# A change to a kernel

A Trainium2 kernel in Tile for eight cores. Each change is traced through the code before it is run; then its result is given, and at the end why.

## The inputs

From the reference program:

~~~python
D_MODEL = 1024
BATCH = 1
SEQ = 256
DEPTH = 1
MOBA_HEAD_DIM = 64
MOBA_HEADS = (D_MODEL // 2) // MOBA_HEAD_DIM
MOBA_WIDTH = MOBA_HEADS * MOBA_HEAD_DIM
MOBA_BLOCK = 256
MOBA_TOPK = 3
Q_BLOCK = 128
GLA_HEADS = 4
GLA_VAL_DIM = (D_MODEL // 2) // GLA_HEADS
GLA_KEY_DIM = GLA_VAL_DIM // 2
GLA_VWIDTH = GLA_HEADS * GLA_VAL_DIM
GLA_KWIDTH = GLA_HEADS * GLA_KEY_DIM
GLA_GATE_RANK = 16
GLA_GATE_TAU = 16.0
GLA_CHUNK = 64
MIX_WIDTH = MOBA_WIDTH + GLA_VWIDTH
IN_COLS = 3 * MOBA_WIDTH + 2 * GLA_KWIDTH + 2 * GLA_VWIDTH + GLA_GATE_RANK
D_FF = 256 * ((8 * D_MODEL // 3 + 255) // 256)
CONV_WIDTH = 3
ROPE_THETA = 10000.0
EPS = 1e-6
kernel_name = "hymba_moba_gla_convglu"
_drawn_inputs = setup_float32
def setup_float32(seed: int = 0) -> dict:
    key = jax.random.key(0)
    ks = jax.random.split(key, 16)
    f32 = jnp.float32
    D, L = D_MODEL, DEPTH
    nrm = lambda k, shape, fan: jax.random.normal(k, shape, f32) * (fan ** -0.5)
    return {
        "x": jax.random.normal(ks[0], (BATCH, SEQ, D), f32),
        "attn_norm_g": 1.0 + 0.02 * jax.random.normal(ks[1], (L, D), f32),
        "w_in": nrm(ks[2], (L, D, IN_COLS), D),
        "w_gate_up": nrm(ks[3], (L, GLA_GATE_RANK, GLA_KWIDTH), GLA_GATE_RANK),
        "b_gate": 0.1 * jax.random.normal(ks[4], (L, GLA_KWIDTH), f32),
        "gla_norm_g": 1.0 + 0.02 * jax.random.normal(ks[5], (L, GLA_HEADS, GLA_VAL_DIM), f32),
        "w_out": nrm(ks[6], (L, MIX_WIDTH, D), MIX_WIDTH),
        "ffn_norm_g": 1.0 + 0.02 * jax.random.normal(ks[7], (L, D), f32),
        "w_ffn_up": nrm(ks[8], (L, D, 2 * D_FF), D),
        "conv_w": nrm(ks[9], (L, CONV_WIDTH, 2 * D_FF), CONV_WIDTH),
        "conv_b": 0.02 * jax.random.normal(ks[10], (L, 2 * D_FF), f32),
        "w_ffn_down": nrm(ks[11], (L, D_FF, D), D_FF),
        "final_norm_g": 1.0 + 0.02 * jax.random.normal(ks[12], (D,), f32),
    }
def setup_float32(seed=0):
    import zlib
    import numpy as np
    out = dict(_drawn_inputs(seed))
    spreads = {}
    factors = {'attn_norm_g': 2.83,
     'b_gate': 3.184,
     'gla_norm_g': 6.462,
     'ffn_norm_g': 4.105,
     'conv_b': 4.192,
     'final_norm_g': 2.892}
    for name, (base, spread) in spreads.items():
        noise = np.random.default_rng([zlib.crc32(name.encode()), seed]).standard_normal(out[name].shape)
        drawn = base * np.exp(spread * noise) if base else spread * noise
        out[name] = __import__('jax').numpy.asarray(drawn.astype(out[name].dtype))
    for name, factor in factors.items():
        out[name] = (out[name] * factor).astype(out[name].dtype)
    return out
def setup_inputs():
    return {k: jnp.asarray(v).astype(jnp.bfloat16) for k, v in setup_float32(0).items()}
~~~

## The kernel

This version passes the check below.

~~~python
import contextlib
import numpy as np
import ml_dtypes
import concourse.bass as bass
from concourse import mybir
BF = mybir.dt.bfloat16
F32 = mybir.dt.float32
AF = mybir.ActivationFunctionType
OP = mybir.AluOpType
AX = mybir.AxisListType
RG = [list(range(8))]
S = 256
EPS = 1e-6
FT = [(0, 128), (128, 128), (256, 96)]
def input_shard_spec():
    ax = ("core_a", "core_b", "hbm")
    return {"w_out": (None, None, ax), "w_ffn_down": (None, ax, None)}
def _consts():
    bf = ml_dtypes.bfloat16
    p = np.arange(128)[:, None]
    pos = np.arange(S, dtype=np.float64)[None, :]
    ang = pos / (10000.0 ** ((p % 32) / 32.0))
    sel = [(4 * (p % 16) + q == np.arange(64)[None, :]).astype(np.float32) for q in range(4)]
    j = np.arange(64)[None, :]
    sel += [((p % 16 == j // 4) & (p // 16 == 2 * (j % 4) + c)).astype(np.float32) for c in range(2)]
    k = np.arange(64)
    blk = np.where(k[:, None] // 4 == k[None, :] // 4, 1.0 / 1024, 0.0).astype(np.float32)
    blk = np.concatenate([blk, np.zeros_like(blk)])
    return (np.concatenate([np.cos(ang), np.sin(ang)], 1).astype(bf),
            np.concatenate(sel, 1).astype(bf), blk)
def kernel(tc, ins, outs):
    nc = tc.nc
    dcs_np, sel_np, blk_np = _consts()
    dcs_d = nc.inline_tensor(dcs_np, name="c_dcs")
    sel_d = nc.inline_tensor(sel_np, name="c_sel")
    blk_d = nc.inline_tensor(blk_np, name="c_blk")
    pe, ve, ac, gp, sy = nc.tensor, nc.vector, nc.scalar, nc.gpsimd, nc.sync
    w_in = ins["w_in"][0].rearrange("(k p) c -> p k c", p=128)
    x_d = ins["x"][0]
    ET = mybir.EngineType
    with tc.sbuf_pool(name="sb", bufs=1) as P, tc.psum_pool(name="ps", bufs=1) as Q, \
            tc.manual_schedule(engines={ET.PE, ET.Activation, ET.DVE, ET.SP, ET.Pool}), contextlib.ExitStack() as stack:
        def sb(shape, dt, name):
            return P.tile(shape, dt, name=name)
        def ps(shape, dt, name, bank):
            return Q.tile(shape, dt, name=name, tag=f"b{bank}")
        xin = [sb([128, 1024], BF, f"x{i}") for i in range(2)]
        prm = sb([8, 128], BF, "prm")
        dcs = sb([128, 512], BF, "dcs")
        wA = sb([128, 8, 16], BF, "wA")
        wB = sb([128, 8, 2, 64], BF, "wB")
        wD = sb([128, 8, 2, 64], BF, "wD")
        wC = sb([128, 8, 4, 64], BF, "wC")
        gup = sb([128, 64], BF, "gup")
        bB = sb([128, 64], BF, "bB")
        gB = sb([128, 64], BF, "gB")
        sy.dma_start(out=xin[0][:], in_=x_d[0:128, :])
        pid = sy.partition_id()
        gpid = gp.partition_id()
        o64 = pid * 64
        hh = pid // 2
        oth = (hh * 4 + 1 - pid) * 64
        ac.dma_start(out=prm[:], in_=ins["attn_norm_g"][0].rearrange("(k p) -> k p", p=128))
        ac.dma_start(out=xin[1][:], in_=x_d[128:256, :])
        ac.preload_act_table_set("natural_log_exp_and_others")
        sy.dma_start(out=wA[:], in_=w_in[:, :, 3072:3088])
        sy.dma_start(out=wB[:, :, 0, :], in_=w_in[:, :, bass.ds(hh * 64 + 1536, 64)])
        sy.dma_start(out=gup[:], in_=ins["w_gate_up"][0][:, bass.ds(hh * 64, 64)].unsqueeze(0).to_broadcast([8, 16, 64]))
        sy.dma_start(out=wB[:, :, 1, :], in_=w_in[:, :, bass.ds(hh * 64 + 1792, 64)])
        sy.dma_start(out=bB[:], in_=ins["b_gate"][0, bass.ds(hh * 64, 64)].partition_broadcast(128))
        sy.dma_start(out=wD[:, :, 1, :], in_=w_in[:, :, bass.ds(o64 + 512, 64)])
        sy.dma_start(out=dcs[:], in_=dcs_d[:])
        sy.dma_start(out=wD[:, :, 0, :], in_=w_in[:, :, bass.ds(o64, 64)])
        sy.dma_start(out=wC[:, :, 0, :], in_=w_in[:, :, bass.ds(o64 + 2560, 64)])
        sy.dma_start(out=wC[:, :, 1, :], in_=w_in[:, :, bass.ds(o64 + 2048, 64)])
        sy.dma_start(out=wC[:, :, 2, :], in_=w_in[:, :, bass.ds(oth + 2048, 64)])
        sy.dma_start(out=wC[:, :, 3, :], in_=w_in[:, :, bass.ds(o64 + 1024, 64)])
        gcol = sb([128, 1], BF, "gcol")
        sy.dma_start(out=gB[:], in_=ins["gla_norm_g"].rearrange("o h d -> o (h d)")[0, bass.ds(o64, 64)].partition_broadcast(128))
        wO = sb([128, 8, 128], BF, "wO")
        wo_d = ins["w_out"][0].rearrange("(s r q) d -> s q r d", s=2, q=64)
        for s in range(2):
            sy.dma_start(out=wO[s * 64:(s + 1) * 64], in_=wo_d[s])
        sy.dma_start(out=gcol[:], in_=ins["ffn_norm_g"].rearrange("o d -> d o")[bass.ds(pid * 128, 128), :])
        cvr = sb([8, 352], BF, "cvr")
        sy.dma_start(out=cvr[0:6, :], in_=ins["conv_w"][0].rearrange("j (h c) -> (j h) c", h=2)[:, bass.ds(pid * 352, 352)])
        sy.dma_start(out=cvr[6:8, :], in_=ins["conv_b"].rearrange("o (h c) -> (o h) c", h=2)[:, bass.ds(pid * 352, 352)])
        wU = [sb([128, 4, 2, 352], BF, f"wU{k}") for k in range(2)]
        wu_d = ins["w_ffn_up"][0].rearrange("(k p) (h c) -> p k h c", p=128, h=2)
        def load_up(k, h, c0, c1):
            sy.dma_start(out=wU[k][:, :, h, c0:c1], in_=wu_d[:, k * 4:k * 4 + 4, h, bass.ds(pid * 352 + c0, c1 - c0)])
        for k in range(2):
            for h in range(2):
                load_up(k, h, 0, 256)
        load_up(0, 0, 256, 352)
        wF = sb([128, 3, 1024], BF, "wF")
        wf_d = ins["w_ffn_down"][0]
        sel = sb([128, 384], BF, "sel")
        blk = sb([128, 64], F32, "blk")
        fs = [sb([128, 1], F32, f"fs{a}") for a in range(2)]
        for f in fs:
            gp.memset(f[:], 0.0)
        fg = sb([64, 256], BF, "fg")
        one = sb([128, 128], BF, "one")
        ve.memset(one[:], 1.0)
        wrm = sb([128, 512], BF, "wrm")
        ve.memset(wrm[:], 0.0)
        eps = sb([128, 1], F32, "eps")
        ve.memset(eps[:], EPS)
        inv1k = sb([128, 1], BF, "inv1k")
        ve.memset(inv1k[:], 1.0 / 1024)
        m4 = sb([128, 4], F32, "m4")
        bd = sb([128, 4, 64], BF, "bd")
        wAT = sb([128, 128], BF, "wAT")
        wG = sb([128, 8, 64], BF, "wG")
        irs = sb([128, 2], F32, "irs")
        dr = sb([128, 2, 128], BF, "dr")
        q2 = sb([128, 256], BF, "q2")
        kr = sb([128, 256], BF, "kr")
        qh = sb([128, 4, 2, 32], BF, "qh")
        for t in (q2[64:128, :], kr[64:128, :], qh[0:64, :, 1, :], qh[64:128, :, 0, :]):
            ve.memset(t, 0.0)
        c18 = sb([128, 192], BF, "c18")
        ve.memset(c18[:], 0.125)
        ident = sb([128, 128], BF, "ident")
        U = sb([128, 128], BF, "U")
        Bm = sb([128, 128], BF, "Bm")
        Dm = sb([128, 128], BF, "Dm")
        mneg = sb([128, 128], BF, "mneg")
        kh = sb([128, 4, 256], BF, "kh")
        msk = sb([128, 2, 192], BF, "msk")
        hs = [sb([128, 2, 258], BF, f"hs{t}") for t in range(3)]
        xsl = sb([128, 2, 128], BF, "xsl")
        csR = sb([128, 2, 256], F32, "csR")
        R = sb([128, 256], F32, "R")
        gp.affine_select(ident[:], one[:], [[1, 128]], OP.is_equal, 0.0, base=0, channel_multiplier=-1)
        gp.affine_select(U[:], one[:], [[1, 128]], OP.is_ge, 0.0, base=0, channel_multiplier=-1)
        gp.affine_select(Bm[:], one[:], [[32, 4], [0, 32]], OP.is_ge, 0.0, base=15, channel_multiplier=-1)
        gp.tensor_tensor(Dm[:], U[:], Bm[:], OP.subtract)
        gp.affine_select(mneg[:], wrm[:, 0:128], [[-1, 128]], OP.is_ge, 1e30, base=0, channel_multiplier=1)
        for h in range(4):
            ve.memset(kh[:, h], 0.0)
        dup = [sb([128, 2, 64], BF, f"dup{i}") for i in range(2)]
        rot = sb([128, 2, 2, 32], BF, "rot")
        for i in range(2):
            gp.affine_select(dup[i][:], wrm[:, 0:128].rearrange("p (c n) -> p c n", c=2), [[0, 2], [-1, 64]], OP.not_equal, 1.0,
                             base=-64 * i, channel_multiplier=1)
        for c in range(2):
            gp.affine_select(rot[:, :, c, :], wrm[:, 0:64].rearrange("p (s n) -> p s n", s=2), [[-64, 2], [-1, 32]],
                             OP.not_equal, (-1.0, 1.0)[c], base=(-32, 0)[c], channel_multiplier=1)
        for r in range(2):
            gp.affine_select(msk[:, r, 0:128], c18[:, 0:128], [[64, 4], [1, 32]], OP.is_ge, 0.0, base=32 * r,
                             channel_multiplier=-1)
            gp.affine_select(msk[:, r, 128:192], c18[:, 0:64], [[64, 2], [1, 32]], OP.is_ge, 0.0, base=32 * r,
                             channel_multiplier=-1)
        for t in range(3):
            gp.memset(hs[t][:, :, 0:2], 0.0)
        def warm(n, bank):
            w = ps([128, 512], F32, f"wm{nc.next_id()}", bank)
            for _ in range(n):
                pe.matmul(w[:], lhsT=wrm[:, 0:128], rhs=wrm[:], start=True, stop=True)
        warm(4, 5)
        ss = sb([128, 2], F32, "ss")
        rs = sb([128, 2], F32, "rs")
        junk = sb([128, 1024], BF, "junk")
        xT = sb([128, 8, 256], BF, "xT")
        gat = sb([128, 8], F32, "gat")
        pg = ps([128, 8], BF, "pg", 7)
        pxT = [[ps([128, 4, 128], BF, f"pxT{i}{b}", ((0, 1), (3, 4))[i][b]) for b in range(2)] for i in range(2)]
        def ev(i, k0, k1):
            ve.tensor_tensor(xT[:, k0:k1, i * 128:(i + 1) * 128], pxT[i][k0 // 4][:, k0 % 4:k0 % 4 + k1 - k0, :],
                             gat[:, k0:k1].unsqueeze(2).to_broadcast([128, k1 - k0, 128]), OP.mult)
        ve.tensor_reduce(m4[:], ident[:].rearrange("p (m e r) -> p e m r", m=2, e=4), AX.XY, OP.add)
        gp.tensor_tensor(bd[:], gup[:].unsqueeze(1).to_broadcast([128, 4, 64]), m4[:].unsqueeze(2).to_broadcast([128, 4, 64]), OP.mult)
        pe.transpose(pg[:], prm[0:8, :], ident[0:8, 0:8])
        ve.tensor_copy(gat[:], pg[:])
        wap = ps([128, 128], BF, "wap", 6)
        for i in range(2):
            for k in range(8):
                pe.transpose(pxT[i][k // 4][:, k % 4, :], xin[i][:, k * 128:(k + 1) * 128], ident[:])
                if (i, k) == (1, 3):
                    pe.transpose(wap[:], wA[:].rearrange("p k r -> p (k r)"), ident[:])
            ac.activation(junk[:], xin[i][:], AF.Square, accum_out=ss[:, i:i + 1])
        ev(0, 0, 4)
        ev(0, 4, 6)
        ve.tensor_copy(wAT[:], wap[:])
        ev(0, 6, 8)
        ev(1, 0, 4)
        ev(1, 4, 8)
        wGp = [ps([128, 4, 64], F32, f"wGp{m}", (2, 5)[m]) for m in range(2)]
        for m in range(2):
            g = slice(64 * m, 64 * m + 64)
            pe.matmul(wGp[m][:].rearrange("p e c -> p (e c)"), lhsT=wAT[g, :], rhs=bd[g].rearrange("p e c -> p (e c)"), start=True, stop=True)
        lms = sb([128, 2], F32, "lms")
        rs16 = sb([128, 2], BF, "rs16")
        nrs = sb([128, 2], F32, "nrs")
        ac.activation(lms[:], ss[:], AF.Ln, bias=eps[:], scale=1.0 / 1024)
        ac.activation(rs16[:], lms[:], AF.Exp, scale=-0.5)
        ac.activation(irs[:], lms[:], AF.Exp, scale=0.5)
        ac.activation(rs[:], lms[:], AF.Exp, scale=-0.5)
        for m in range(2):
            ac.copy(wG[:, 4 * m:4 * m + 4, :], wGp[m][:])
        R_p = ps([128, 256], F32, "R_p", 7)
        for i in range(2):
            pe.matmul(R_p[:, i * 128:(i + 1) * 128], lhsT=rs16[:, i:i + 1].to_broadcast([128, 128]), rhs=ident[:], start=True, stop=True)
        ac.copy(R[:], R_p[:])
        for i in range(2):
            ve.tensor_scalar(dr[:, i, :], ident[:], irs[:, i:i + 1], None, OP.mult)
        qk = ps([128, 256], F32, "qk", 4)
        def proj(ks):
            for k in ks:
                pe.matmul(qk[:], lhsT=wD[:, k].rearrange("p s c -> p (s c)"), rhs=xT[:, k, :], start=(k == 0), stop=(k == 7))
        gqk = ps([128, 256], F32, "gqk", 3)
        def gproj(ks):
            for k in ks:
                pe.matmul(gqk[:], lhsT=wB[:, k].rearrange("p s c -> p (s c)"), rhs=xT[:, k, :], start=(k == 0), stop=(k == 7))
        za = sb([128, 2, 64], F32, "za")
        rc = sb([128, 2, 256], BF, "rc")
        ls = sb([128, 2, 2, 64], BF, "ls")
        gqs = sb([128, 256], BF, "gqs")
        rf = sb([128, 4], F32, "rf")
        qx = sb([128, 256], BF, "qx")
        kx = sb([128, 4, 256], BF, "kx")
        mx = sb([128, 2], F32, "mx")
        sm = sb([128, 2], F32, "sm")
        pr = sb([128, 384], BF, "pr")
        vn = sb([128, 2, 194], BF, "vn")
        gp.memset(vn[:, :, 192:193], 1.0)
        ex = sb([128, 2, 64], F32, "ex")
        gs = sb([128, 2, 64], F32, "gs")
        AT = sb([128, 6, 2, 32], BF, "AT")
        ATf = AT[:].rearrange("p j r t -> p (j r t)")
        osq = sb([128, 2, 128], BF, "osq")
        ors = sb([128, 2], F32, "ors")
        yn = sb([128, 2, 128], BF, "yn")
        yT = sb([128, 256], BF, "yT")
        pt = sb([128, 384], BF, "pt")
        hv = [slice(i * 128, (i + 1) * 128) for i in range(2)]
        Y = sb([128, 8, 256], BF, "Y")
        X1 = sb([128, 8, 256], BF, "X1")
        SSs = [sb([128, 8], F32, f"SS{i}") for i in range(2)]
        xr = sb([128, 2, 128], BF, "xr")
        drs = [sb([128, 1024], BF, f"drecv{a}") for a in range(2)]
        FGs = [sb([64, 8, 256], BF, f"FG{a}") for a in range(2)]
        cc = stack.enter_context(tc.collective(
            replica_groups=RG, shared_outs=[t[:] for t in (Y, X1, *SSs, xr, *drs, *FGs)], sems=19))
        ve.tensor_tensor(csR[:, 0], dcs[:, 0:256], R[:], OP.mult)
        gp.tensor_tensor(csR[:, 1], dcs[:, 256:512], R[:], OP.mult)
        zn = [ps([128, 64], F32, f"zn{i}", i) for i in range(2)]
        zm = sb([128, 2, 64], F32, "zm")
        def zproj(i, ks):
            for k in ks:
                pe.matmul(zn[i][:], lhsT=xT[:, k, i * 128:(i + 1) * 128], rhs=wG[:, k, :], start=(k == 0), stop=False)
        gproj(range(4))
        for i in range(2):
            zproj(i, range(8))
            pe.matmul(zn[i][:], lhsT=dr[:, i, :], rhs=bB[:], start=False, stop=True)
        gproj(range(4, 8))
        for i in range(2):
            ac.activation(za[:, i], zn[i][:], AF.Abs, scale=rs[:, i:i + 1])
            if i == 1:
                ve.tensor_tensor(gqs[:], gqk[:], R[:], OP.mult)
            ve.tensor_scalar(zm[:, i], zn[i][:], 0.0, rs[:, i:i + 1], OP.min, OP.mult)
        ac.activation(za[:], za[:], AF.Exp, scale=-1.0)
        ac.activation(za[:], za[:], AF.Ln, bias=1.0)
        ve.tensor_scalar(nrs[:], rs[:], -1.0, None, OP.mult)
        ve.tensor_scalar(lms[:], lms[:], -0.5, None, OP.mult)
        proj(range(5))
        gd = [ps([128, 256], F32, f"gd{s}", (0, 6)[s]) for s in range(2)]
        for s in (0, 1):
            pe.matmul(gd[s][:], lhsT=dup[s][:].rearrange("p c n -> p (c n)"), rhs=gqs[:], start=True, stop=True)
        proj(range(5, 8))
        gds = [sb([128, 256], BF, f"gds{s}") for s in range(2)]
        for s in (0, 1):
            ac.copy(gds[s][:], gd[s][:])
        for i in range(2):
            ve.tensor_tensor(ls[:, i], zm[:, i].unsqueeze(1).to_broadcast([128, 2, 64]),
                             za[:, i].unsqueeze(1).to_broadcast([128, 2, 64]), OP.subtract)
        for c in range(2):
            ve.tensor_tensor(rc[:, c], qk[:], csR[:, c], OP.mult)
        G = ps([128, 2, 256], F32, "G", 1)
        l0, l1 = [ls[:, i].rearrange("p c d -> p (c d)") for i in range(2)]
        pe.matmul(G[:, 0, 0:128], lhsT=l0, rhs=U[:], start=True, stop=True)
        pe.matmul(G[:, 0, 128:256], lhsT=l0, rhs=one[:], start=True, stop=False)
        pe.matmul(G[:, 0, 128:256], lhsT=l1, rhs=U[:], start=False, stop=True)
        pe.matmul(G[:, 1, 0:128], lhsT=l0, rhs=Dm[:], start=True, stop=True)
        pe.matmul(G[:, 1, 128:256], lhsT=l1, rhs=Dm[:], start=True, stop=True)
        r_p = ps([128, 2, 64], F32, "r_p", 7)
        for i in range(2):
            for k in range(8):
                pe.matmul(r_p[:, i], lhsT=xT[:, k, i * 128:(i + 1) * 128], rhs=wC[:, k, 0, :], start=(k == 0), stop=(k == 7))
        qkr = [ps([64, 256], F32, f"qkr{s}", (2, 5)[s]) for s in range(2)]
        for c in range(2):
            for s in (1, 0):
                pe.matmul(qkr[s][:], lhsT=ident[:, 64 * s:64 * s + 64] if c == 0 else rot[:, s].rearrange("p a n -> p (a n)"),
                          rhs=rc[:, c], start=(c == 0), stop=(c == 1))
        G4 = G[:, 0].rearrange("p (j r t) -> p j r t", j=4, r=2)
        for r in range(2):
            lo = slice(64 * r, 64 * r + 64)
            ac.activation(rf[lo, :], G4[lo, :, r, 15], AF.Copy, scale=1.0 / 16)
        ac.activation(qx[:], G[:, 1], AF.Exp, scale=1.0 / 16)
        def kexp(j):
            n = 64 * (j + 1)
            ac.activation(kx[:, j, 0:n], G[:, 0, 0:n], AF.Exp, bias=rf[:, j:j + 1], scale=-1.0 / 16)
        def khat(j):
            n = 64 * (j + 1)
            ve.tensor_tensor(kh[:, j, 0:n], gds[1][:, 0:n], kx[:, j, 0:n], OP.mult)
        sc = [ps([128, 128 * (i + 1)], F32, f"sc{i}", (4, 2)[i])[:] for i in range(2)]
        def smax(i):
            ve.tensor_reduce(mx[:, i:i + 1], sc[i][:], AX.X, OP.min)
        def sexp(i):
            ac.activation(pr[:, 128 * i:128 * (2 * i + 1)], sc[i][:], AF.Exp, bias=mx[:, i:i + 1], scale=-1.0)
        v_p = [ps([128, 192], F32, f"v_p{i}", (3, 5)[i]) for i in range(2)]
        def vproj(i, ks=range(8)):
            for k in ks:
                pe.matmul(v_p[i][:], lhsT=xT[:, k, i * 128:(i + 1) * 128],
                          rhs=wC[:, k].rearrange("p s c -> p (s c)")[:, 64:256], start=(k == 0), stop=(k == 7))
        pA = [ps([128, 192], F32, f"pA{r}", (0, 6)[r]) for r in range(2)]
        def gscore(jc):
            for j, c in jc:
                for r in range(2):
                    pe.matmul(pA[r][:, c * 32:(c + 1) * 32], lhsT=kh[:, j, 128 * (c // 4):128 * (c // 4) + 128],
                              rhs=qh[:, j, r, :], start=True, stop=True)
        def amask(c0, c1):
            for r in range(2):
                ve.tensor_tensor(AT[:, c0:c1, r, :], pA[r][:, c0 * 32:c1 * 32].rearrange("p (j t) -> p j t", t=32),
                                 msk[:, r, c0 * 32:c1 * 32].rearrange("p (j t) -> p j t", t=32), OP.mult)
        def gateexp(i):
            ac.activation(ex[:, i], r_p[:, i], AF.Exp, scale=nrs[:, i:i + 1])
        def vals(i, c0, c1):
            ve.tensor_tensor(vn[:, i, c0:c1], v_p[i][:, c0:c1], rs[:, i:i + 1].to_broadcast([128, c1 - c0]), OP.mult)
        oy = [ps([128, (193, 128)[i]], F32, f"oy{i}", (1, 7)[i]) for i in range(2)]
        def osquare(i):
            ac.activation(osq[:, i], oy[i][:, 0:128], AF.Square, accum_out=ors[:, i:i + 1])
        def ors_ln(i):
            ac.activation(ors[:, i:i + 1], ors[:, i:i + 1], AF.Ln, bias=eps[:], scale=1.0 / 128)
        def ors_exp(i):
            ac.activation(ors[:, i:i + 1], ors[:, i:i + 1], AF.Exp, bias=lms[:, i:i + 1], scale=-0.5)
        def ynat(i):
            ve.scalar_tensor_tensor(yn[:, i, 64:128], oy[i][:, 0:64], ors[:, i:i + 1], gs[:, i], OP.mult, OP.mult)
        def ymoba(i):
            ve.tensor_tensor(yn[:, i, 0:64], oy[i][:, 128:192], sm[:, i:i + 1].to_broadcast([128, 64]), OP.mult)
        kexp(0)
        kexp(1)
        for r in range(2):
            lo = slice(64 * r, 64 * r + 64)
            ve.tensor_tensor(qh[lo, :, r, :], *[t[lo, :].rearrange("p (j r t) -> p j r t", j=4, r=2)[:, :, r, :] for t in (gds[0], qx)], OP.mult)
        khat(0)
        khat(1)
        kexp(2)
        ac.copy(kr[0:64, :], qkr[1][:])
        ve.tensor_scalar(q2[0:64, :], qkr[0][:], -0.125, None, OP.mult)
        khat(2)
        kexp(3)
        vproj(0, range(2))
        gscore(((0, 0), (1, 1)))
        vproj(0, range(2, 4))
        amask(0, 2)
        khat(3)
        gateexp(0)
        gateexp(1)
        pe.matmul(sc[0], lhsT=ident[:], rhs=mneg[:], start=True, stop=False)
        pe.matmul(sc[1][:, 128:256], lhsT=ident[:], rhs=mneg[:], start=True, stop=False)
        pe.matmul(sc[0], lhsT=q2[:, 0:128], rhs=kr[:, 0:128], start=False, stop=True)
        pe.matmul(sc[1][:, 128:256], lhsT=q2[:, 128:256], rhs=kr[:, 128:256], start=False, stop=True)
        pe.matmul(sc[1][:, 0:128], lhsT=q2[:, 128:256], rhs=kr[:, 0:128], start=True, stop=True)
        vproj(0, range(4, 8))
        smax(0)
        smax(1)
        for i in range(2):
            ac.activation(ex[:, i], ex[:, i], AF.Ln, bias=1.0)
        gscore(((2, 2), (2, 4), (3, 3), (3, 5)))
        sexp(0)
        vals(0, 0, 128)
        vals(0, 128, 192)
        ac.activation(ex[:], ex[:], AF.Exp, scale=-1.0)
        sexp(1)
        vproj(1, range(3))
        pt_p = ps([128, 128], BF, "pt_p", 4)
        pe.transpose(pt_p[:], pr[:, 0:128], ident[:])
        pe.matmul(oy[0][:, 0:128], lhsT=ATf[:, 0:128], rhs=vn[:, 0, 0:128], start=True, stop=True)
        vproj(1, range(3, 7))
        ve.tensor_tensor(gs[:], r_p[:], gB[:].unsqueeze(1).to_broadcast([128, 2, 64]), OP.mult)
        for i in range(2):
            gp.tensor_copy(xsl[:, i, :], xin[i][:, bass.ds(gpid * 128, 128)])
        gp.tensor_tensor(gs[:], gs[:], ex[:], OP.mult)
        osquare(0)
        ors_ln(0)
        ors_exp(0)
        ve.tensor_copy(pt[:, 0:128], pt_p[:])
        pe.matmul(oy[0][:, 128:193], lhsT=pt[:, 0:128], rhs=vn[:, 0, 128:193], start=True, stop=True)
        vproj(1, range(7, 8))
        amask(2, 6)
        pt_q = ps([128, 256], BF, "pt_q", 2)
        for b in (1, 2):
            pe.transpose(pt_q[:, (b - 1) * 128:b * 128], pr[:, b * 128:(b + 1) * 128], ident[:])
        ac.copy(pt[:, 128:384], pt_q[:])
        ve.reciprocal(sm[:, 0:1], oy[0][:, 192:193])
        vals(1, 0, 128)
        ymoba(0)
        pe.matmul(oy[1][:], lhsT=ATf[:, 128:256], rhs=vn[:, 0, 0:128], start=True, stop=False)
        pe.matmul(oy[1][:], lhsT=ATf[:, 256:384], rhs=vn[:, 1, 0:128], start=False, stop=True)
        ynat(0)
        vals(1, 128, 192)
        osquare(1)
        ors_ln(1)
        ors_exp(1)
        yTp = ps([128, 256], BF, "yTp", 6)
        qv = [slice(q * 64, (q + 1) * 64) for q in range(4)]
        x1p = [ps([128, 64], F32, f"x1p{q}", (5, 1, 3)[q]) for q in range(3)]
        om1 = ps([128, 65], F32, "om1", 0)
        pe.transpose(yTp[:, hv[0]], yn[:, 0], ident[:])
        pe.matmul(om1[:], lhsT=pt[:, 128:256], rhs=vn[:, 0, 128:193], start=True, stop=False)
        pe.matmul(om1[:], lhsT=pt[:, 256:384], rhs=vn[:, 1, 128:193], start=False, stop=True)
        ve.tensor_copy(yT[:, hv[0]], yTp[:, hv[0]])
        ve.reciprocal(sm[:, 1:2], om1[:, 64:65])
        ve.tensor_tensor(yn[:, 1, 0:64], om1[:, 0:64], sm[:, 1:2].to_broadcast([128, 64]), OP.mult)
        ynat(1)
        warm(2, 2)
        for q in range(3):
            pe.matmul(x1p[q][:], lhsT=xsl[:, q // 2, :], rhs=ident[:, qv[q % 2]], start=True, stop=False)
        pe.transpose(yTp[:, hv[1]], yn[:, 1], ident[:])
        ve.tensor_copy(yT[:, hv[1]], yTp[:, hv[1]])
        ac.preload_act_table_set("abs_reciprocal_sqrt_and_small")
        gcf = sb([128, 1], F32, "gcf")
        def send(i, out, in_, **kw):
            n = cc.remote_dma_broadcast_einops(out, in_, remote_sem=cc.sems[i], **kw)
            cc.wait_inc(cc.sems[i], n, acquire=[out])
        for q in range(4):
            send((0, 9, 16, 17)[q], Y[:, :, qv[q]], yT[:, qv[q]], repeat="R p f -> S p R f")
        ve.tensor_copy(gcf[:], gcol[:])
        x1g = sb([128, 256], BF, "x1g")
        sqs = sb([128, 256], BF, "sqs")
        x1o = sb([128, 2, 8, 16], BF, "x1o")
        x1n = sb([128, 2, 128], BF, "x1n")
        ssp = ps([128, 2], F32, "ssp", 4)
        sso = [sb([128, 1], F32, f"sso{i}") for i in range(2)]
        def rowsq(i):
            pe.matmul(ssp[:, i:i + 1], lhsT=sqs[:, hv[i]], rhs=inv1k[:], start=True, stop=True)
            ve.tensor_copy(sso[i][:], ssp[:, i:i + 1])
        def outproj(q):
            for r in range(8):
                pe.matmul(x1p[q][:], lhsT=wO[:, r, :], rhs=Y[:, r, qv[q]], start=False, stop=(r == 7))
        def x1out(q):
            ve.tensor_tensor(x1g[:, qv[q]], x1p[q][:], gcf[:].to_broadcast([128, 64]), OP.mult)
            ac.activation(sqs[:, qv[q]], x1p[q][:], AF.Square)
        def x1own(q):
            ac.copy(x1o[:, :, 2 * q:2 * q + 2, :], x1p[q][:].rearrange("p (s a t) -> p a s t", a=2, t=16))
        for q in range(2):
            outproj(q)
            x1out(q)
        x1p.append(ps([128, 64], F32, "x1p3", 6))
        pe.matmul(x1p[3][:], lhsT=xsl[:, 1, :], rhs=ident[:, qv[1]], start=True, stop=False)
        cvT = sb([128, 3, 8], F32, "cvT")
        cvp = ps([128, 3, 8], BF, "cvp", 7)
        for t, (c0, cn) in enumerate(FT):
            pe.transpose(cvp[0:cn, t, :], cvr[:, c0:c0 + cn], ident[0:8, 0:8])
        ve.tensor_copy(cvT[:, 0:2, :], cvp[:, 0:2, :])
        ve.tensor_copy(cvT[0:96, 2, :], cvp[0:96, 2, :])
        def cv(t, j, h):
            cn = FT[t][1]
            return cvT[0:cn, t, j * 2 + h:j * 2 + h + 1]
        dg = sb([96, 2, 3, 96], BF, "dg")
        dg1 = sb([128, 3, 128], BF, "dg1")
        warm(1, 2)
        outproj(2)
        x1out(2)
        rowsq(0)
        outproj(3)
        x1out(3)
        ve.memset(wU[0][0:1, 0, 1, 256:257], 0.0)
        for k, h in ((0, 1), (1, 0), (1, 1)):
            load_up(k, h, 256, 352)
        for q in range(4):
            x1own(q)
        for i, sl in ((1, slice(0, 64)), (10, slice(64, 128)), (3, None), (2, hv[1])):
            if sl is None:
                send(i, SSs[0][:].unsqueeze(2), sso[0][:], repeat="R p f -> S p R f")
            else:
                send(i, X1[:, :, sl], x1g[:, sl], repeat="R p f -> S p R f")
        hT = [sb([128, 256], BF, f"hT{t}") for t in range(3)]
        hps = [[ps([128, 2, 128], F32, f"hp{t}{b}", (t, 6 - t)[b]) for b in range(2)] for t in range(2)]
        hp2 = [ps([128, 256], F32, f"hp2{h}", (2, 0)[h]) for h in range(2)]
        def hreg(t, h, lo, n):
            cn = FT[t][1]
            return hp2[h][0:cn, lo:lo + n] if t == 2 else hps[t][lo // 128][:, h, lo % 128:lo % 128 + n]
        def up(t, lo, n, hs_=(0, 1), ks=range(8)):
            c0, cn = FT[t]
            for h in hs_:
                for k in ks:
                    pe.matmul(hreg(t, h, lo, n), lhsT=wU[k // 4][:, k % 4, h, c0:c0 + cn], rhs=X1[:, k, lo:lo + n],
                              start=(k == 0), stop=(k == 7))
        up(0, 0, 64)
        up(0, 64, 64, (0,))
        rowsq(1)
        up(0, 64, 64, (1,))
        tot = [sb([128, 1], F32, f"tot{i}") for i in range(2)]
        def rsum(i):
            ve.tensor_reduce(tot[i][:], SSs[i][:], AX.X, OP.add)
        rsum(0)
        for j in range(3):
            ve.tensor_scalar(dg1[:, j, :], ident[:], cv(1, j, 0), None, OP.mult)
        for h in range(1):
            for j in range(3):
                ve.tensor_scalar(dg[:, h, j, :], ident[0:96, 0:96], cv(2, j, h), None, OP.mult)
        send(12, SSs[1][:].unsqueeze(2), sso[1][:], repeat="R p f -> S p R f")
        xnp = ps([128, 2, 128], BF, "xnp", 3)
        for a in range(2):
            pe.transpose(xnp[:, a, :], x1o[:, a].rearrange("p s t -> p (s t)"), ident[:])
        tot16 = [sb([128, 1], BF, f"tot16{i}") for i in range(2)]
        rbp = ps([128, 256], F32, "rbp", 7)
        rb = sb([128, 256], F32, "rb")
        def rstd(i):
            ac.activation(tot16[i][:], tot[i][:], AF.Abs_reciprocal_sqrt, bias=eps[:])
        def rbc(i):
            pe.matmul(rbp[:, hv[i]], lhsT=tot16[i][:].to_broadcast([128, 128]), rhs=ident[:], start=True, stop=True)
            ve.tensor_copy(rb[:, hv[i]], rbp[:, hv[i]])
        def scale(t, hs_, lo, n):
            cn = FT[t][1]
            if t == 2:
                ve.tensor_tensor(hs[t][0:cn, hs_, 2:258], hreg(t, hs_, 0, 256), rb[0:cn, :], OP.mult)
                return
            ve.tensor_tensor(hs[t][0:cn, hs_, 2 + lo:2 + lo + n], hreg(t, hs_, lo, n),
                             rb[0:cn, lo:lo + n].unsqueeze(1).to_broadcast([cn, 2, n]), OP.mult)
        gts = [sb([128, 256], BF, f"gt{t}") for t in range(3)]
        def silu(t, g, vbias):
            cn = FT[t][1]
            ac.activation(gts[t][0:cn, :], g, AF.Silu, bias=cv(t, 3, 0) if vbias else 0.0)
        def gate(t, v):
            cn = FT[t][1]
            v4, g4 = [y.rearrange("p (s a t) -> p s a t", a=2, t=16) for y in (v, gts[t][0:cn, :])]
            o4 = hT[t][0:cn, :].rearrange("p (a s t) -> p s a t", a=2, t=16)
            if t < 2:
                ve.tensor_tensor(o4, v4, g4, OP.mult)
            else:
                for a in range(2):
                    ve.scalar_tensor_tensor(o4[:, :, a, :], v4[:, :, a, :], cv(t, 3, 1), g4[:, :, a, :], OP.add, OP.mult)
        cw = [sb([128, 3, 256], BF, f"cw{t}") for t in range(2)]
        cg = sb([128, 256], BF, "cg")
        cg1 = sb([128, 128], BF, "cg1")
        cp = sb([128, 2, 128], BF, "cp")
        def taps(t, js=(2, 1, 0)):
            for j in js:
                ac.activation(cw[t][:, j, :], hs[t][:, 1, j:j + 256], AF.Copy, scale=cv(t, j, 1))
        def tapsum(t, js=(1, 0)):
            for j in js:
                if j == 1:
                    ve.scalar_tensor_tensor(cw[t][:, 2, :], cw[t][:, 2, :], cv(t, 3, 1), cw[t][:, j, :], OP.add, OP.add)
                else:
                    ve.tensor_tensor(cw[t][:, 2, :], cw[t][:, 2, :], cw[t][:, j, :], OP.add)
        def gtap(j):
            if j == 2:
                ve.tensor_scalar(cg[:], hs[0][:, 0, 2:258], cv(0, 2, 0), cv(0, 3, 0), OP.mult, OP.add)
            else:
                ve.scalar_tensor_tensor(cg[:], hs[0][:, 0, j:j + 256], cv(0, j, 0), cg[:], OP.mult, OP.add)
        both = slice(0, 2)
        rstd(0)
        up(1, 0, 128, (0,), range(7))
        rbc(0)
        rsum(1)
        rstd(1)
        up(1, 0, 128, (0,), range(7, 8))
        scale(0, both, 0, 128)
        up(1, 0, 128, (1,))
        ac.copy(x1n[:], xnp[:])
        send(4, xr[:], x1n[:], rearrange="R (S t) a d -> S (R t) a d", sizes=dict(t=16))
        ve.memset(wF[0:1, :, 0:1], 0.0)
        for t, (c0, cn) in enumerate(FT):
            sy.dma_start(out=wF[0:cn, t, :], in_=wf_d[c0:c0 + cn, :])
        sy.dma_start(out=sel[:], in_=sel_d[:])
        sy.dma_start(out=blk[:], in_=blk_d[:])
        sy.dma_start(out=fg[:], in_=ins["final_norm_g"].rearrange("(q j) -> q j", q=4).partition_broadcast(16))
        ac.preload_act_table_set("silu_and_others")
        for h in range(1, 2):
            for j in range(3):
                ve.tensor_scalar(dg[:, h, j, :], ident[0:96, 0:96], cv(2, j, h), None, OP.mult)
        up(0, 128, 128, (0,))
        up(0, 128, 128, (1,), range(4))
        rbc(1)
        up(0, 128, 128, (1,), range(4, 8))
        scale(1, both, 0, 128)
        gp.tensor_scalar(cg1[:], hs[1][:, 0, 2:130], cv(1, 2, 0), cv(1, 3, 0), OP.mult, OP.add)
        for j in (1, 0):
            gp.tensor_scalar(cp[:, j, :], hs[1][:, 0, j:j + 128], cv(1, j, 0), None, OP.mult)
            gp.tensor_tensor(cg1[:], cg1[:], cp[:, j, :], OP.add)
        scale(0, both, 128, 128)
        gtap(2)
        taps(0)
        up(1, 128, 128)
        gtap(1)
        scale(1, both, 128, 128)
        gtap(0)
        up(2, 0, 256)
        taps(1, (2,))
        silu(0, cg[:], False)
        taps(1, (1, 0))
        tapsum(0, (1,))
        scale(2, 0, 0, 256)
        tapsum(0, (0,))
        gate(0, cw[0][:, 2, :])
        hc1 = ps([128, 128], F32, "hc1", 7)
        for j in range(3):
            pe.matmul(hc1[:], lhsT=dg1[:, j, :], rhs=hs[1][:, 0, 128 + j:256 + j], start=(j == 0), stop=(j == 2))
        ac.activation(gts[1][:, 0:128], cg1[:], AF.Silu)
        ac.activation(gts[1][:, 128:256], hc1[:], AF.Silu, bias=cv(1, 3, 0))
        tapsum(1, (1,))
        scale(2, 1, 0, 256)
        tapsum(1, (0,))
        gate(1, cw[1][:, 2, :])
        hc2 = [ps([96, 256], F32, f"hc2{h}", 1 + h) for h in range(2)]
        def conv_pe(h):
            for j in range(3):
                pe.matmul(hc2[h][:], lhsT=dg[:, h, j, :], rhs=hs[2][0:96, h, j:j + 256], start=(j == 0), stop=(j == 2))
        dps = [[[None, None], [None, None]], [[None, None], [None, None]]]
        DB = (((3, 4), (5, 6)), ((0, 7), (1, 2)))
        def down(t, a, hs_=(0, 1), es=range(2)):
            cn = FT[t][1]
            for h in hs_:
                for e in es:
                    if t == 0:
                        dps[a][h][e] = ps([128, 256], F32, f"dp{a}{h}{e}", DB[a][h][e])
                    pe.matmul(dps[a][h][e][:], lhsT=hT[t][0:cn, a * 128:(a + 1) * 128],
                              rhs=wF[0:cn, t, h * 512 + e * 256:h * 512 + e * 256 + 256], start=(t == 0), stop=(t == 2))
        conv_pe(0)
        down(0, 0)
        conv_pe(1)
        down(0, 1, (0,))
        silu(2, hc2[0][:], True)
        ac.preload_act_table_set("abs_reciprocal_sqrt_and_small")
        gate(2, hc2[1][:])
        for t, a, h in ((1, 0, 0), (1, 0, 1), (2, 0, 0), (2, 0, 1), (1, 1, 0), (2, 1, 0)):
            down(t, a, (h,))
        for t in range(3):
            down(t, 1, (1,), (0,))
        dpl = [ps([128, 128], F32, f"dpl{i}", (2, 4)[i]) for i in range(2)]
        for i in range(2):
            for t in range(3):
                cn = FT[t][1]
                pe.matmul(dpl[i][:], lhsT=hT[t][0:cn, 128:256], rhs=wF[0:cn, t, 768 + i * 128:896 + i * 128], start=(t == 0), stop=(t == 2))
        od = outs[0][0].rearrange("(s a t) (q j) -> a (t q) s j", s=8, a=2, q=4)
        for a in range(2):
            ds_ = sb([128, 1024], BF, f"dsend{a}")
            for h in range(2):
                ve.tensor_copy(ds_[:, h * 512:h * 512 + 256], dps[a][h][0][:])
                if (a, h) != (1, 1):
                    ac.copy(ds_[:, h * 512 + 256:h * 512 + 512], dps[a][h][1][:])
                else:
                    for i in range(2):
                        ac.copy(ds_[:, 768 + i * 128:896 + i * 128], dpl[i][:])
                if (a, h) == (1, 1):
                    pieces = ((13, slice(512, 768)), (18, slice(768, 1024)))
                else:
                    pieces = ((((5, 14), (6,))[a][h], slice(h * 512, h * 512 + 512)),)
                for i, hs_ in pieces:
                    send(i, drs[a][:, hs_], ds_[:, hs_], rearrange="R (S t) d -> S (R t) d", sizes=dict(t=16))
        fin = [ps([64, 256], F32, f"fin{a}", (3, 5)[a]) for a in range(2)]
        def resid(a):
            for c in range(2):
                pe.matmul(fin[a][:, c * 128:(c + 1) * 128], lhsT=sel[:, 256 + c * 64:320 + c * 64], rhs=xr[:, a, :],
                          start=(c == 0), stop=False)
        resid(0)
        fr = [sb([64, 1], F32, f"fr{a}") for a in range(2)]
        ft = [ps([64, 1], F32, f"ft{a}", (4, 6)[a]) for a in range(2)]
        fj = [sb([64, 256], BF, f"fj{a}") for a in range(2)]
        fo = [sb([64, 256], BF, f"fo{a}") for a in range(2)]
        fw = [sb([64, 256], BF, f"fw{a}") for a in range(2)]
        def fsum(a, qs):
            for q in qs:
                pe.matmul(fin[a][:], lhsT=sel[:, q * 64:(q + 1) * 64], rhs=drs[a][:, q * 256:(q + 1) * 256], start=False, stop=(q == 3))
        def fsq(a):
            ac.activation(fj[a][:], fin[a][:], AF.Square, accum_out=fs[a][0:64])
        def fmean(a):
            pe.matmul(ft[a][:], lhsT=blk[:], rhs=fs[a][:], start=True, stop=True)
        def frstd(a):
            ac.activation(fr[a][:], ft[a][:], AF.Abs_reciprocal_sqrt, bias=eps[0:64])
        fsum(0, range(2))
        fsum(0, range(2, 4))
        fsq(0)
        ve.tensor_tensor(fw[0][:], fin[0][:], fg[:], OP.mult)
        resid(1)
        fsum(1, range(3))
        fmean(0)
        fsum(1, range(3, 4))
        frstd(0)
        ve.tensor_scalar(fo[0][:], fw[0][:], fr[0][:], None, OP.mult)
        fsq(1)
        ve.tensor_tensor(fw[1][:], fin[1][:], fg[:], OP.mult)
        fmean(1)
        frstd(1)
        ve.tensor_scalar(fo[1][:], fw[1][:], fr[1][:], None, OP.mult)
        for a, i, p0, p1, q in ((0, 7, 0, 32, sy), (0, 15, 32, 64, ac), (1, 8, 0, 32, sy), (1, 11, 32, 64, sy)):
            send(i, FGs[a][p0:p1], fo[a][p0:p1], repeat="R p f -> S p R f")
            q.dma_start(out=od[a, p0:p1], in_=FGs[a][p0:p1])
~~~

## The check

Each version is built for the chip and then run in the instruction-level simulator with its race detector on. The run must end, and the outputs must be finite and agree with the reference within bounds. A version can fail by a data race, a semaphore race, a deadlock, NaN or inf, wrong values, a read of memory that it has not written, or a refusal by the build. The simulator fills memory that was never written with NaN and refuses most reads of bytes that still belong to an earlier tile. Tile gives a tile its slot at its first write; tiles of one tag take their slots in the order in which the code first writes them, while other ready work may be reordered; a deadlock over slots is found when the kernel is built.

## Change 1, to the kernel above

~~~diff
--- before.py
+++ after.py
@@ -541,13 +541,11 @@
         cp = sb([128, 2, 128], BF, "cp")
         def taps(t, js=(2, 1, 0)):
             for j in js:
-                ac.activation(cw[t][:, j, :], hs[t][:, 1, j:j + 256], AF.Copy, scale=cv(t, j, 1))
+                f, b = (AF.Identity, cv(t, 3, 1)) if j == 2 else (AF.Copy, 0.0)
+                ac.activation(cw[t][:, j, :], hs[t][:, 1, j:j + 256], f, bias=b, scale=cv(t, j, 1))
         def tapsum(t, js=(1, 0)):
             for j in js:
-                if j == 1:
-                    ve.scalar_tensor_tensor(cw[t][:, 2, :], cw[t][:, 2, :], cv(t, 3, 1), cw[t][:, j, :], OP.add, OP.add)
-                else:
-                    ve.tensor_tensor(cw[t][:, 2, :], cw[t][:, 2, :], cw[t][:, j, :], OP.add)
+                ve.tensor_tensor(cw[t][:, 2, :], cw[t][:, 2, :], cw[t][:, j, :], OP.add)
         def gtap(j):
             if j == 2:
                 ve.tensor_scalar(cg[:], hs[0][:, 0, 2:258], cv(0, 2, 0), cv(0, 3, 0), OP.mult, OP.add)
@@ -557,12 +555,18 @@
         rstd(0)
         up(1, 0, 128, (0,), range(7))
         rbc(0)
+        ac.copy(x1n[:], xnp[:])
         rsum(1)
         rstd(1)
+        ac.preload_act_table_set("silu_and_others")
         up(1, 0, 128, (0,), range(7, 8))
         scale(0, both, 0, 128)
+        scale(1, both, 0, 128)
+        gp.tensor_scalar(cg1[:], hs[1][:, 0, 2:130], cv(1, 2, 0), cv(1, 3, 0), OP.mult, OP.add)
+        for j in (1, 0):
+            gp.tensor_scalar(cp[:, j, :], hs[1][:, 0, j:j + 128], cv(1, j, 0), None, OP.mult)
+            gp.tensor_tensor(cg1[:], cg1[:], cp[:, j, :], OP.add)
         up(1, 0, 128, (1,))
-        ac.copy(x1n[:], xnp[:])
         send(4, xr[:], x1n[:], rearrange="R (S t) a d -> S (R t) a d", sizes=dict(t=16))
         ve.memset(wF[0:1, :, 0:1], 0.0)
         for t, (c0, cn) in enumerate(FT):
@@ -570,7 +574,6 @@
         sy.dma_start(out=sel[:], in_=sel_d[:])
         sy.dma_start(out=blk[:], in_=blk_d[:])
         sy.dma_start(out=fg[:], in_=ins["final_norm_g"].rearrange("(q j) -> q j", q=4).partition_broadcast(16))
-        ac.preload_act_table_set("silu_and_others")
         for h in range(1, 2):
             for j in range(3):
                 ve.tensor_scalar(dg[:, h, j, :], ident[0:96, 0:96], cv(2, j, h), None, OP.mult)
@@ -578,11 +581,6 @@
         up(0, 128, 128, (1,), range(4))
         rbc(1)
         up(0, 128, 128, (1,), range(4, 8))
-        scale(1, both, 0, 128)
-        gp.tensor_scalar(cg1[:], hs[1][:, 0, 2:130], cv(1, 2, 0), cv(1, 3, 0), OP.mult, OP.add)
-        for j in (1, 0):
-            gp.tensor_scalar(cp[:, j, :], hs[1][:, 0, j:j + 128], cv(1, j, 0), None, OP.mult)
-            gp.tensor_tensor(cg1[:], cg1[:], cp[:, j, :], OP.add)
         scale(0, both, 128, 128)
         gtap(2)
         taps(0)
~~~

### Trace

1. The diff, hunk by hunk.
 - `taps`: tap j=2 becomes `AF.Identity` with `bias=cv(t, 3, 1)`; the others stay `AF.Copy` with bias 0.0. Touches `cw[t]`, `hs[t]`, `cvT`.
 - `tapsum`: the j==1 form with the `cv(t, 3, 1)` add is replaced by a plain `ve.tensor_tensor` for both j.
 - After `rbc(0)`: `ac.copy(x1n[:], xnp[:])` moves ahead of `rsum(1)`/`rstd(1)`; `ac.preload_act_table_set("silu_and_others")` moves to just after `rstd(1)`.
 - After `scale(0, both, 0, 128)`: `scale(1, both, 0, 128)` and the five gpsimd ops on `cg1`/`cp` arrive, ahead of `up(1, 0, 128, (1,))`.
 - The old sites of the copy, the preload, `scale(1, ...)` and the gpsimd ops are deleted.

2. Bias algebra. Before: cw2 = tap2, then (cw2 + bias) + tap1, then + tap0. After: tap2 carries the bias, then + tap1, then + tap0. The bias enters once in both; only rounding to bf16 differs. `cv(t, 3, 1)` is `cvT[0:cn, t, 7:8]`, row 7 of `cvr`, the second half of `conv_b`. For t=0 and 1, cn=128, so the operand is [128,1] fp32 in SBUF, legal as an activation pointer operand. `cvT[:, 0:2, :]` is written by `ve.tensor_copy(cvT[:, 0:2, :], cvp[:, 0:2, :])` well before. This closes.

3. Does `Identity` or a moved preload leave a function out of the active set? `rstd(0)` and `rstd(1)` both precede the new silu preload, and the next `Abs_reciprocal_sqrt` is in `frstd`, after its own preload. The Trainium skill's ScalarE page says cheap functions such as copy and identity sit in every set. Closed.

4. `x1n` copy: `xnp` (bank 3) is filled by the two `pe.transpose(xnp[:, a, :], ...)` above `rstd`, so the earlier copy still follows its writers, and `send(4, ...)` still follows the copy. Closed.

5. `scale(1, both, 0, 128)`: who writes its operands? With t=1 the body is `ve.tensor_tensor(hs[t][0:cn, hs_, 2 + lo:2 + lo + n], hreg(t, hs_, lo, n), rb[...])`. `hreg(1, slice(0,2), 0, 128)` gives `hps[1][0][:, 0:2, 0:128]`: the whole [128, 2, 128] fp32 tile `hp10`, 1024 bytes per partition in bank 1. h=0 is bytes 0-511; h=1 is bytes 512-1023. `rb[:, 0:128]` is written by `rbc(0)`, so that operand is in place.

6. The writers of `hp10` in code order are now:
 - `up(1, 0, 128, (0,), range(7))`: h=0, k=0..6, with `start` at k=0.
 - `up(1, 0, 128, (0,), range(7, 8))`: h=0, k=7, `stop`.
 - `up(1, 0, 128, (1,))`: h=1, k=0..7, now after the scale and the gpsimd ops.
 At the scale, h=0 is complete, but bytes 512-1023 have had no write under this tile. Earlier `up` calls were `up(0, 0, 64)` and the `up(0, 64, 64, ...)` pair, into `hps[0][0]`, tag b0. No other call names t=1 before the scale.

7. Could dependency tracking put the matmuls first anyway? Tile records read-after-write from accesses traced so far; an untraced later write cannot be a source for an earlier read. The later matmuls instead get a write-after-read edge on the scale. DVE therefore reads h=1 first on every schedule, with no race or cycle from this pair.

8. What lies in those bytes? Tag b1 earlier held `pxT01`, `zn1`, `G` ([128,2,256] fp32, 2 KiB, the full bank), `oy0` (772 bytes) and `x1p1` (256 bytes). Bytes 512-771 were last written by `oy0`, and 772-1023 by `G`. They belong to earlier tiles of the tag, which the simulator refuses to have read. If the refusal did not come, `hs[1][:, 1, 2:130]` would hold stale attention numbers times `rb`, and `taps(1)` would carry them into `cw[1]` and the output; no second scale over lo=0 repairs it.

9. The moved gpsimd ops read `hs[1][:, 0, ...]`, h=0 only, columns 0..129: 0-1 from the `gp.memset`, 2-129 from the scale just above. Their inputs are right, and no PSUM is touched. `rbc(1)` and `scale(1, both, 128, 128)` keep their order, with `up(1, 128, 128)` ahead of the latter.

10. Weighing: the bias fold, the table move and the copy move hold. The fault is `scale(1, both, 0, 128)` reading the h=1 half of `hp10` before `up(1, 0, 128, (1,))` writes it. It is certain on every schedule and is met at the read itself, before any output could be compared; wrong values would be only the later consequence. Expected: refusal of a read of bytes holding another tile's data.

Verdict before the run: it reads memory that it has not written, or goes out of bounds (chance of passing: 3 in 100).

### Result

The version read memory that it had not written, or went out of bounds.

~~~text
concourse.bass_interp.WorkerFailure: Worker process crashed during simulation: 1 (exit code 1), 2 (exit code 1), 3 (exit code 1), 4 (exit code 1), 5 (exit code 1), 6 (exit code 1), 7 (exit code 1), 8 (exit code 1)
Worker 1 raised RuntimeError: Attempt to read data for psum tensor hp10_627 (id: 43) accessed memory that's potentially conflicting with
- G_385 (line 46, id: 17)
- oy0_423 (line 46, id: 27)
~~~

## Trying a fix

Steps 6 and 8 found this. The refused read is of `hp10_627` (id 43); `G_385` (id 17) and `oy0_423` (id 27) own its unwritten h=1 bytes. The repair must put `up(1, 0, 128, (1,))` before `scale(1, both, 0, 128)`; no other scale shares the slip.

~~~diff
--- before.py
+++ after.py
@@ -562,4 +562,5 @@
         up(1, 0, 128, (0,), range(7, 8))
         scale(0, both, 0, 128)
+        up(1, 0, 128, (1,))
         scale(1, both, 0, 128)
         gp.tensor_scalar(cg1[:], hs[1][:, 0, 2:130], cv(1, 2, 0), cv(1, 3, 0), OP.mult, OP.add)
@@ -567,5 +568,4 @@
             gp.tensor_scalar(cp[:, j, :], hs[1][:, 0, j:j + 128], cv(1, j, 0), None, OP.mult)
             gp.tensor_tensor(cg1[:], cg1[:], cp[:, j, :], OP.add)
-        up(1, 0, 128, (1,))
         send(4, xr[:], x1n[:], rearrange="R (S t) a d -> S (R t) a d", sizes=dict(t=16))
         ve.memset(wF[0:1, :, 0:1], 0.0)
~~~

Both halves of `hp10` are then written before DVE reads them, and the TensorE order stays as it was. The early copy, the early table set, the bias fold and the scale ahead of `rbc(1)` are kept. No tile is added. The remaining risks are the rounding of the bias into the bf16 tap and a fault hidden behind the refused read, for instance in the moved Pool work; both look small, since its operands are complete by then. Chance of passing: 93 in 100.

The patched version passed the check.

The run confirms that all of `hp10` is written before the scale reads it; it was not run on a chip. The patch cures the fault with only the needed order. It gives up the scale's place, and the Pool work's, ahead of `up(1, 0, 128, (1,))`. Scaling h=0 alone before that call and h=1 after it might keep the Pool part, but `scale` would have to change, since for `t < 2` it broadcasts `rb` to both halves with `to_broadcast([cn, 2, n])`; this was not run. The kept hunks passed together, so none is proven alone.

## Why change 1 failed

The rule is the checker's, stated under "The check": the simulator refuses most reads of bytes that still belong to an earlier tile, this DVE read among them. Before the change, `up(1, 0, 128, (1,))` stood ahead of the scale and protected it.

A chip would be harmed too. The Trainium skill's PSUM page says that data persists until it is written, so leftover values would be scaled and the result would be wrong without an error (not run).

The trace in hindsight. Steps 5 to 8 decided it and hold: operand shape, writers in order, and the owners of the unwritten half. The patched version keeps the bias fold, the earlier `x1n` copy and the earlier silu preload, so its pass agrees with steps 2 to 4 in the simulator. It also agrees with step 9 on the inputs of the Pool work, which still follows the scale directly.

To carry over. When a consumer is moved earlier among split producer calls, list which slices of its whole operand each call writes, and check that every slice is written before the read, especially in a PSUM bank reused through one tag.
